# A change to a kernel

A Trainium2 kernel in Tile. Each change is traced through the code before it is run; then its result is given, and at the end why.

## The inputs

From the reference program:

~~~python
D_MODEL = 1024
BATCH = 1
SEQ = 1024
DEPTH = 2
N_REC_LAYERS = (DEPTH + 1) // 2
N_ATT_LAYERS = DEPTH // 2
D_A = D_MODEL // 2
A_HEADS = 4
A_BLOCK = D_A // A_HEADS
CONV_WIDTH = 4
CONV_PAD = (2, 1)
RGLRU_C = 8.0
D_B = D_MODEL // 2
B_HEADS = 4
B_DK = D_B // B_HEADS
B_DV = D_B // B_HEADS
CHUNK = 32
REC_IN = 2 * D_A + 5 * D_B
REC_SPLITS = (D_A, 2 * D_A, 2 * D_A + D_B, 2 * D_A + 2 * D_B, 2 * D_A + 3 * D_B, 2 * D_A + 4 * D_B)
HEAD_DIM = 64
N_Q_HEADS = D_MODEL // HEAD_DIM
N_KV_HEADS = 4
GROUP = N_Q_HEADS // N_KV_HEADS
WINDOW = 128
QBLOCK = 128
ROPE_THETA = 10000.0
QKV_OUT = (N_Q_HEADS + 2 * N_KV_HEADS) * HEAD_DIM
D_FF = 4 * D_MODEL
EPS = 1e-6
kernel_name = "hybrid_rglru_hgrn2_swa_encoder"
_first_inputs = setup_inputs
_narrow_inputs = setup_inputs
~~~

The reference program's inputs, by name, type and shape:

~~~text
x: float32 [1, 1024, 1024]
norm_g: float32 [2, 4, 1024]
rec_w_in: float32 [1, 1024, 3584]
rec_conv_w: float32 [1, 4, 512]
rec_conv_b: float32 [1, 512]
rg_w_r: float32 [1, 2, 4, 128, 128]
rg_b_r: float32 [1, 2, 512]
rg_w_i: float32 [1, 2, 4, 128, 128]
rg_b_i: float32 [1, 2, 512]
rg_lambda: float32 [1, 2, 512]
hgrn_lb_logits: float32 [2, 1, 512]
hgrn_norm_g: float32 [1, 512]
rec_w_out: float32 [1, 1024, 1024]
att_w_qkv: float32 [1, 1024, 1536]
att_sinks: float32 [1, 16]
att_w_o: float32 [1, 1024, 1024]
mlp_w1: float32 [2, 1024, 4096]
mlp_w2: float32 [2, 4096, 1024]
~~~

## The kernel

This version passes the check below. Parts that the changes do not touch are left out, as marked.

~~~python
from contextlib import ExitStack, contextmanager
import concourse.bass as bass
import concourse.tile as tile
from concourse import mybir
from concourse.masks import make_identity
from concourse._compat import with_exitstack
F32 = mybir.dt.float32
F32R = mybir.dt.float32r
BF16 = mybir.dt.bfloat16
U32 = mybir.dt.uint32
AF = mybir.ActivationFunctionType
ALU = mybir.AluOpType
AX = mybir.AxisListType
PSUM = bass.MemoryType.PSUM
DRAM = bass.MemoryType.DRAM
P = 128
D = 1024
S = 1024
KT = D // P
NB = S // P
DFF = 4 * D
EPS = 1e-6
DA = D // 2
DB = D // 2
HEADS = 4
HD = 64
NQ = 16
NKV = 4
GRP = NQ // NKV
TINY = 2.0 ** -60
ATT_ORDER = ("K00 Q010 Q000 K01 Q011 Q001 V00 !U00 !U01 !U02 V01 !U03 Q100 !U06 Q110 !U04 "
             "!U07 U05 Q101 !U11 !U12 !U10 !U13 Q111 Q200 U14 Q210 !U17 !U15 U16 Q201 Q211 "
             "K10 K11 V10 !U20 !U21 !U22 V11 !U23 Q300 Q310 !U24 !U26 !U27 !U32 !U33 !U30 "
             "!U25 Q301 Q311 !U31 !U34 !U35 !U36 U37")
REC_ORDER = ("X0 X1 L0 X2 A3 L1 X3 G0 L2 L3 V0 Q1 Q0 Z1 "
             "Z0 S0 z0 s0 z1 !O0 V1 S1 s1 Z3 Q2 G1 !O1 V2 "
             "Z2 G2 S2 z2 s2 !O2 z3 V3 Q3 S3 G3 s3 O3")
TABLES = {
    AF.Gelu_apprx_tanh: "gelu_apprx_tanh_and_others",
    AF.Sigmoid: "sigmoid_and_others",
    AF.Tanh: "sigmoid_and_others",
    AF.Exp: "natural_log_exp_and_others",
    AF.Ln: "natural_log_exp_and_others",
    AF.Sqrt: "sqrt_and_others",
}
@with_exitstack
def trunk_kernel(ctx, tc, x, norm_g, rec_w_in, rec_conv_w, rec_conv_b, rg_w_r, rg_b_r, rg_w_i,
                 rg_b_i, rg_lambda, hgrn_lb_logits, hgrn_norm_g, rec_w_out, att_w_qkv, att_sinks,
                 att_w_o, mlp_w1, mlp_w2, cos_t, sin_t, out):
    nc = tc.nc
    V, A, G, T, Y = nc.vector, nc.scalar, nc.gpsimd, nc.tensor, nc.sync
    cst = ctx.enter_context(tc.tile_pool(name="cst", bufs=1))
    xp = ctx.enter_context(tc.tile_pool(name="xp", bufs=8))
    yp = ctx.enter_context(tc.tile_pool(name="yp", bufs=8))
    wp = ctx.enter_context(tc.tile_pool(name="wp", bufs=2))
    dr = ctx.enter_context(tc.tile_pool(name="dr", bufs=1, space=DRAM))
    ident = cst.tile([P, P], F32, name="ident")
    make_identity(nc, ident)
    psum = ctx.enter_context(tc.tile_pool(name="psum", bufs=1, space=PSUM))
    mm_state = {"n": 0, "att": False}
    def mm_ps(tag="mm"):
        if tag == "mm":
            mm_state["n"] += 1
            tag = "m0" if mm_state["att"] else f"m{mm_state['n'] % 2}"
        elif tag == "s":
            tag = "m1"
        return psum.tile([P, 512], F32, tag=tag, name=tag, bufs=4 if tag == "aux" else 2)
    @contextmanager
    def phase(name, **kw):
        with tc.tile_pool(name=name, bufs=1, **kw) as pool:
            mm_state["att"] = name == "att"
            yield pool
    def split(hi, lo, src, eng=None):
        A.activation(hi, src, AF.Copy)
        (eng or V).tensor_tensor(lo, src, hi, op=ALU.subtract)
    def load_split(dram_view, shape, pool, tag, bufs):
        raw = wp.tile(shape, F32, tag="raw", name="raw")
        Y.dma_start(raw, dram_view)
        both = pool.tile(shape[:1] + [2] + shape[1:], F32R, tag=tag, name=tag + "hl", bufs=bufs)
        hi, lo = both[:, 0], both[:, 1]
        split(hi, lo, raw, G if mm_state.get('pool_lo') else None)
        return hi, lo
    ahead = {}
    def load_w1(w, c0):
        if (id(w.tensor), c0, w.offset) in ahead:
            return ahead.pop((id(w.tensor), c0, w.offset))
        return load_split(w[:, c0:c0 + P].rearrange("(k p) c -> p k c", p=P), [P, KT, P], wp, "w1", 3)
    def prefetch(jobs):
        for w, c0 in jobs:
            ahead[id(w.tensor), c0, w.offset] = load_w1(w, c0)
    def proj(xt, w, half, fine=False):
        xh, xl = xt
        wh, wl = w
        o = mm_ps()
        nw = 256 if fine else 512
        for c0 in range(0, 512, nw):
            n = 0
            for k in range(KT):
                for a, b in ((wh, xh), (wh, xl), (wl, xh)):
                    T.matmul(o[:, c0:c0 + nw], a[:, k, :], b[k // 4][half][:, k % 4, c0:c0 + nw],
                             start=(n == 0), stop=(n == 3 * KT - 1))
                    n += 1
        return o
    def run_slabs(xt, jobs, fine=False):
        for hf in range(2):
            for w, evac in jobs:
                evac(hf, proj(xt, w, hf, fine))
    def rsqrt_mean(pool, ss, n, cnt, tag, act):
        def small(t):
            return pool.tile([P, n], F32, tag=tag + t, name=t, bufs=3)
        ms, y, e, r = (small(t) for t in "myer")
        V.tensor_scalar(ms, ss, 1.0 / cnt, EPS, op0=ALU.mult, op1=ALU.add)
        act(y, ms, AF.Ln)
        act(y, y, AF.Exp, scale=-0.5)
        V.tensor_tensor(e, y, y, op=ALU.mult)
        V.tensor_tensor(e, e, ms, op=ALU.mult)
        V.tensor_scalar(e, e, -0.5, 1.5, op0=ALU.mult, op1=ALU.add)
        V.tensor_tensor(r, y, e, op=ALU.mult)
        return r
    def rsqrt_neg2(pool, src, tag, junk=None):
        def small(t):
            return pool.tile([P, 1], F32, tag=tag + t, name=t, bufs=3)
        if junk is None:
            junk = pool.tile([P, D], BF16, tag="junk", name="junk", bufs=1)
        ss, ms, sq, y, e, r = (small(t) for t in "amsyer")
        A.activation(junk, src, AF.Square, accum_out=ss)
        V.tensor_scalar(ms, ss, 1.0 / D, EPS, op0=ALU.mult, op1=ALU.add)
        mm_state["sqrt"] = A.activation(sq, ms, AF.Sqrt)
        V.reciprocal(y, sq)
        V.scalar_tensor_tensor(e, y, ms[:, 0:1], y, op0=ALU.mult, op1=ALU.mult)
        V.scalar_tensor_tensor(r, e, -3.0, y, op0=ALU.add, op1=ALU.mult)
        return r
    def x_tile(name, dt=F32R):
        return xp.tile([P, 4, 512], dt, tag="x", name=name)
    class Acts:
        def __init__(self, strassen):
            self.strassen = strassen
            self.h, self.l, self.f = ([[None, None], [None, None]] for _ in range(3))
        def __iter__(self):
            return iter((self.h, self.l))
        def blocks(self, sh):
            for i in range(2):
                if not (self.strassen and sh):
                    self.h[i][sh], self.l[i][sh] = x_tile(f"xh{i}{sh}"), x_tile(f"xl{i}{sh}")
                if self.strassen:
                    self.f[i][sh] = x_tile(f"xf{i}{sh}", F32)
    def load_g(pool, layer, j, bufs=2):
        g = pool.tile([P, D], F32, tag="g", name="g", bufs=bufs)
        Y.dma_start(g, norm_g[layer, j, :].partition_broadcast(P))
        V.tensor_scalar(g, g, -0.5, None, op0=ALU.mult)
        return g
    def normed(pool, hb, g, hg):
        r = rsqrt_neg2(pool, hb, "rp", hg)
        V.scalar_tensor_tensor(hg, hb, r[:, 0:1], g, op0=ALU.mult, op1=ALU.mult)
    def turned(hg, i):
        pt = mm_ps("aux")
        for k in range(4):
            T.transpose(pt[:, k * P:(k + 1) * P], hg[:, (4 * i + k) * P:(4 * i + k + 1) * P], ident)
        return pt.rearrange("p (k c) -> p k c", k=4)
    def block_cols(b):
        return slice((b % 4) * P, (b % 4) * P + P)
    def prep(hg, xt, b):
        sh, blk = b // 4, block_cols(b)
        if b % 4 == 0:
            xt.blocks(sh)
        for i in range(2):
            p4 = turned(hg, i)
            hi, lo = xt.h[i][sh][:, :, blk], xt.l[i][sh][:, :, blk]
            A.activation(hi, p4, AF.Copy)
            V.tensor_tensor(lo, p4, hi, op=ALU.subtract)
            if xt.strassen:
                A.activation(xt.f[i][sh][:, :, blk], p4, AF.Copy)
    def g2_block(b, hids, ws, evac):
        n3 = 3 * len(hids)
        for c in range(2):
            o = mm_ps()
            n = 0
            for (hh, hl), (wh, wl) in zip(hids, ws):
                for p_, q_ in ((hh, wh), (hh, wl), (hl, wh)):
                    T.matmul(o, p_[:, b * P:(b + 1) * P], q_[:, c * 512:(c + 1) * 512],
                             start=(n == 0), stop=(n == n3 - 1))
                    n += 1
            ins = evac(slice(c * 512, (c + 1) * 512), o)
        return ins
    def make_tail(pool, acc, h_src, h_dst, layer, j_post, nxt, nbuf, mb):
        g_post = load_g(pool, layer, j_post, 1 if nxt is None else 2)
        state = {}
        if nxt is not None:
            state["g"] = load_g(pool, *nxt)
            state["xt"] = Acts(nxt[1] == 2)
        def add_norm_last(b, after):
            m = acc[b]
            hb = pool.tile([P, D], F32, tag="hb", name="hb", bufs=nbuf)
            Y.dma_start(hb, h_src[b * P:(b + 1) * P, :])
            mg = pool.tile([P, D], F32, tag="mg", name="mg", bufs=mb)
            ss, ms, sq, y, e, r = (pool.tile([P, n], F32, tag="rt" + t, name=t, bufs=3)
                                   for t, n in zip("amsyer", (2, 1, 1, 1, 1, 1)))
            junk = pool.tile([P, D], BF16, tag="junk", name="junk", bufs=1)
            halves = (slice(0, 512), slice(512, 1024))
            for i, sl in enumerate(halves):
                A.activation(junk[:, sl], m[:, sl], AF.Square, accum_out=ss[:, i:i + 1])
                V.tensor_tensor(mg[:, sl], m[:, sl], g_post[:, sl], op=ALU.mult)
            V.tensor_tensor(ms, ss[:, 0:1], ss[:, 1:2], op=ALU.add)
            V.tensor_scalar(ms, ms, 1.0 / D, EPS, op0=ALU.mult, op1=ALU.add)
            A.activation(sq, ms, AF.Sqrt)
            V.reciprocal(y, sq)
            V.scalar_tensor_tensor(e, y, ms[:, 0:1], y, op0=ALU.mult, op1=ALU.mult)
            V.scalar_tensor_tensor(r, e, -3.0, y, op0=ALU.add, op1=ALU.mult)
            for sl in halves:
                ins = V.scalar_tensor_tensor(hb[:, sl], mg[:, sl], r[:, 0:1], hb[:, sl], op0=ALU.mult, op1=ALU.add)
                if after is not None:
                    tc.add_manual_dep(ins.ins, after.ins.name,
                                      mybir.DependencyInfo(mybir.DependencyClass.NoSync, mybir.DependencyReason.DATA),
                                      reason="evacuate the next block first")
                Y.dma_start(h_dst[b * P:(b + 1) * P, sl], hb[:, sl])
        def add_norm(b, after):
            if nxt is None:
                return add_norm_last(b, after)
            m = acc[b]
            hb = pool.tile([P, D], F32, tag="hb", name="hb", bufs=nbuf)
            Y.dma_start(hb, h_src[b * P:(b + 1) * P, :])
            mg = pool.tile([P, D], F32, tag="mg", name="mg", bufs=mb)
            G.tensor_tensor(mg, m, g_post, op=ALU.mult)
            r = rsqrt_neg2(pool, m, "rt")
            V.scalar_tensor_tensor(hb, mg, r[:, 0:1], hb, op0=ALU.mult, op1=ALU.add)
            Y.dma_start(h_dst[b * P:(b + 1) * P, :], hb)
            normed(pool, hb, state["g"], m)
        def turn(b):
            if nxt is not None:
                prep(acc[b], state["xt"], b)
        return add_norm, turn, state
    def out_proj(ys, w, h_src, h_dst, layer, nxt, pre):
        hid = {}
        def two(k):
            t = xp.tile([P, 2, S], F32R, tag="x", name=f"hx{k}")
            hid[k] = (t[:, 0, :], t[:, 1, :])
            split(*hid[k], ys[k])
        def load_wo(k, pool, tag, bufs):
            return load_split(w[k * P:(k + 1) * P, :], [P, D], pool, tag, bufs)
        def copy(sl, o):
            return A.activation(acc[b][:, sl], o, AF.Copy)
        def add(sl, o):
            return V.tensor_tensor(acc[b][:, sl], o, acc[b][:, sl], op=ALU.add)
        for k in range(4):
            two(k)
        acc = {b: yp.tile([P, D], F32, tag="y", name=f"acc{b}") for b in range(4, NB)}
# ... lines 247 to 249 left out
        with phase("op") as pool:
            for k in (4, 5):
                two(k)
            for k in (6, 7):
                hid[k] = tuple(pool.tile([P, S], F32R, tag="hid", name=f"hid{v}", bufs=4) for v in "hl")
                split(*hid[k], ys[k])
            ws += [load_wo(k, pool, "wo", 4) for k in range(4, KT)]
            acc.update({b: yp.tile([P, D], F32, tag="y", name=f"acc{b}") for b in range(4)})
# ... lines 258 to 276 left out
    hid_d = {2 * p + e: dr.tile([P, S], F32, name=f"hid{2 * p + e}") for p in (first_pair, *last_pairs) for e in range(2)}
    hs_d = [{i: dr.tile([len(ps), P, 512], F32, name=f"hs{c}_{i}") for i in range(1, 8)}
            for c, ps in enumerate(chunk_pairs)]
    place = {p: (c, p - ps[0]) for c, ps in enumerate(chunk_pairs) for p in ps}
    def mlp(xt, hgs, layer, h_src, h_dst, nxt, pre):
        w1, w2 = mlp_w1[layer], mlp_w2[layer]
        f32 = lambda t: t.bitcast(F32)
        def strassen_in(pool):
            raws, ops, sums = {}, {}, {}
            def load(p):
                if p < 2:
                    t = pool.tile([P, KT, 2 * P], F32, tag="x" + "hl"[p] + "_7", name="raw2")
                else:
                    t = xp.tile([P, KT, 2 * P], F32, tag="x", name="raw2")
                Y.dma_start(t, w1[:, 2 * p * P:2 * (p + 1) * P].rearrange("(k p) c -> p k c", p=P))
                raws[p] = [t[:, :, 0:P], t[:, :, P:2 * P]]
            def put(p, i, hl):
                ops[p, i] = hl
            def pre_a(p):
                wh, wl = load_w1(w1, 2 * p * P)
                put(p, 1, (wh[:, 0:4], wl[:, 0:4]))
                put(p, 2, (wh[:, 4:8], wl[:, 4:8]))
            def quarters(p):
                r1, r2 = raws[p]
                return r1[:, 0:4], r1[:, 4:8], r2[:, 0:4], r2[:, 4:8]
            def sums1(p):
                a11, a12, a21, a22 = quarters(p)
                t = wp.tile([P, 2, 4, P], F32, tag="raw", name="s12")
                sums[p, 5], sums[p, 6] = t[:, 0], t[:, 1]
                V.tensor_tensor(t[:, 0], a21, a22, op=ALU.add)
                V.tensor_tensor(t[:, 1], t[:, 0], a11, op=ALU.subtract)
            def sums2(p):
                a11, a12, a21, a22 = quarters(p)
                t = wp.tile([P, 4, P], F32, tag="raw", name="s4")
                sums[p, 3] = t
                V.tensor_tensor(t, a12, sums[p, 6], op=ALU.subtract)
                V.tensor_tensor(a21, a11, a21, op=ALU.subtract)
            def lead_sums(p):
                a11, a12, a21, a22 = quarters(p)
                t = wp.tile([P, 4, P], F32, tag="raw", name="s1")
                sums[p, 5], sums[p, 6], sums[p, 3] = t, a11, a12
                V.tensor_tensor(t, a21, a22, op=ALU.add)
                V.tensor_tensor(a21, a11, a21, op=ALU.subtract)
                V.tensor_tensor(a11, t, a11, op=ALU.subtract)
                V.tensor_tensor(a12, a12, a11, op=ALU.subtract)
            def half(p, e, i, j):
                t = wp.tile([P, 2, KT, P], F32R, tag="w1", name="w1hl", bufs=3)
                h, l = t[:, 0], t[:, 1]
                split(h, l, raws[p][e])
                put(p, i, (h[:, 0:4], l[:, 0:4]))
                put(p, j, (h[:, 4:8], l[:, 4:8]))
            def sum_op(p, i):
                t = pool.tile([P, 2, 4, P], F32R, tag="ws", name="ws", bufs=3)
                split(t[:, 0], t[:, 1], sums.pop((p, i)))
                put(p, i, (t[:, 0], t[:, 1]))
# ... lines 332 to 348 left out
            def act_tiles(i):
                acts[i] = tuple(pool.tile([P, 4, 512], F32R, tag=f"x{v}_{i}", name=f"x{v}_{i}") for v in "hl")
            b11, b21 = xt.f[0][0], xt.f[1][0]
            def turn_far(b):
                blk = block_cols(b)
                h3, l3 = (t[:, :, blk] for t in acts[3])
                p4 = turned(hgs[b], 0)
                V.tensor_tensor(t1[:, :, blk], p4, b11[:, :, blk], op=ALU.subtract)
                p4 = turned(hgs[b], 1)
                A.activation(h3, p4, AF.Copy)
                V.tensor_tensor(l3, p4, h3, op=ALU.subtract)
                V.tensor_tensor(t2[:, :, blk], p4, t1[:, :, blk], op=ALU.subtract)
            def product(o, p, i, first, last):
                (ah, al), (bh, bl) = ops.pop((p, i)), acts[i]
                n = 0
                for k in range(4):
                    for a, b in ((ah, bh), (ah, bl), (al, bh)):
                        T.matmul(o, a[:, k, :], b[:, k, :], start=(first and n == 0), stop=(n == 11),
                                 skip_group_check=not first)
                        n += 1
            banks, temps, outs = {}, {}, {}
            half_s = (slice(0, 512), slice(512, 1024))
            def relu2(p, h, s, src):
                c = outs[p][h][:, half_s[s]]
                A.activation(c, c if src is None else src, AF.Relu)
                A.activation(c, c, AF.Square)
            def p1(p):
                banks[p, "a"] = mm_ps("aux")
                product(banks[p, "a"], p, 1, True, False)
                t = temps[p] = yp.tile([P, S], F32, tag="y", name="u")
                A.activation(t[:, half_s[0]], banks[p, "a"], AF.Copy)
            def p2(p):
                product(banks[p, "a"], p, 2, False, True)
                outs[p] = [yp.tile([P, S], F32, tag="y", name="hid0")]
                relu2(p, 0, 0, banks.pop((p, "a")))
            def store(p):
# ... lines 385 to 393 left out
                s1, s2, s4 = u2, u3, yp.tile([P, 512], F32, tag="y", name="s4")
# ... lines 395 to 400 left out
            def side_by_side(p, i):
# ... lines 402 to 404 left out
                o = banks[p] if i == 4 else mm_ps({3: "m1", 5: "m0", 6: "aux", 7: "m1"}[i])
# ... lines 406 to 409 left out
                elif i == 5:
                    outs[p].append(yp.tile([P, S], F32, tag="y", name="hid1"))
# ... lines 412 to 425 left out
            def rest(p, slot):
# ... lines 427 to 437 left out
                elif slot == 4:
                    banks[p, "d"] = mm_ps("m1")
                    product(banks[p, "d"], p, 5, True, False)
                    outs[p].append(yp.tile([P, S], F32, tag="y", name="hid1"))
# ... lines 442 to 518 left out
        def plain(js, tiles, first, tail, fill):
            add_norm, turn = tail or (None, None)
            hs, ws = [tiles[j][0] for j in js], [tiles[j][1] for j in js]
            def evac(sl, o):
                dst = acc[b][:, sl]
                if first:
                    return A.activation(dst, o, AF.Copy)
                return V.tensor_tensor(dst, o, dst, op=ALU.add)
            for b in range(NB):
                ins = g2_block(b, hs, ws, evac)
                fill(b)
                if tail and b >= 1:
# ... lines 531 to 537 left out
        def split_in_place(h, l):
            A.activation(h, f32(l), AF.Copy)
            V.tensor_tensor(l, f32(l), h, op=ALU.subtract)
        def plain_hid(j, t):
            h, l = t[:, 0], t[:, 1]
            Y.dma_start(f32(l), hid_d[j])
            return h, l
        def plain_w2(j, t):
            raw = wp.tile([P, D], F32, tag="raw", name="raw")
            Y.dma_start(raw, w2[j * P:(j + 1) * P, :])
            split(t[:, 0], t[:, 1], raw)
            return t[:, 0], t[:, 1]
        def hl_tile(pool, tag, **kw):
            return pool.tile([P, 2, S], F32R, tag=tag, name=tag + "hl", **kw)
        ORDER = (1, 6, 2, 7, 5, 4, 3)
        def strassen_out(pool):
            qt = pool.tile([P, 4, 512], F32, tag="f", name="q", bufs=6)
            seq = [(c, i) for c in range(len(chunk_pairs)) for i in ORDER]
            src, ops = {}, {}
            def tile_n(where, tag, dt, name, n, **kw):
                return where.tile([P, 4, 512], dt, tag=tag, name=name, **kw)[:, 0:n]
            def fetch(k):
                c, i = seq[k]
                ps = chunk_pairs[c]
                n = len(ps)
                l = tile_n(xp, "x", F32R, "hidl", n)
                Y.dma_start(f32(l), hs_d[c][i].rearrange("n p c -> p n c"))
                ops[k] = [l]
                if i == 1:
                    rows = w2[2 * ps[0] * P:2 * (ps[-1] + 1) * P, :].rearrange("(n e p) d -> e p n d", e=2, p=P)
                    for name, e, d in (("11", 0, 0), ("12", 0, 1), ("22", 1, 1), ("21", 1, 0)):
                        t = src[c, name] = tile_n(pool, "f", F32, "b" + name, n, bufs=6)
                        Y.dma_start(t, rows[e][:, :, d * 512:(d + 1) * 512])
# ... lines 571 to 581 left out
                wh = tile_n(wp, "w1", F32R, "w2h", n, bufs=3)
# ... lines 583 to 596 left out
                    banks[key] = mm_ps(("m0", "m0", "m1", "m1")[m] if i in (1, 5) else "aux")
                o = banks[key]
                sl = slice(m * P, (m + 1) * P)
                n, last = 0, 3 * len(chunk_pairs[c]) - 1
                for j in range(len(chunk_pairs[c])):
                    for a_, b_ in ((h, wh), (h, wl), (l, wh)):
                        T.matmul(o, a_[:, j, sl], b_[:, j, :], start=(not more and n == 0), stop=(n == last),
                                 skip_group_check=more)
                        n += 1
                lo, hi = slice(0, 512), slice(512, 1024)
                dst = {1: qt[:, m, :], 6: qt[:, m, :], 2: acc[m][:, lo], 7: acc[4 + m][:, hi],
                       5: acc[4 + m][:, hi], 4: acc[4 + m][:, lo], 3: acc[m][:, hi]}[i]
                if i == 1 and c == 0:
                    A.activation(dst, o, AF.Copy)
                else:
                    V.tensor_tensor(dst, o, dst, op=ALU.add)
            def finish():
                for m in range(4):
                    q = qt[:, m, :]
                    V.tensor_tensor(acc[m][:, 512:1024], acc[m][:, 512:1024], q, op=ALU.add)
                for m in range(4):
                    t = acc[4 + m].rearrange("p (e c) -> p e c", e=2)
                    q = qt[:, m:m + 1, :].to_broadcast([P, 2, 512])
                    V.tensor_tensor(t, t, q, op=ALU.add)
            return seq, fetch, prep, group, finish
        with phase("mlp1", reuse_waits="tile") as pool:
            strassen_in(pool)
        with phase("mlp2", reuse_waits="tile") as pool:
            seq, fetch, prep, group, finish = strassen_out(pool)
            tiles = {}
            hids = {j: plain_hid(j, hl_tile(xp, "x")) for j in (0, 1)}
            for j in (0, 1):
                split_in_place(*hids[j])
                tiles[j] = hids[j], plain_w2(j, hl_tile(wp, "w1", bufs=3))
            fetch(0)
            fetch(1)
            acc += [yp.tile([P, D], F32, tag="y", name=f"acc{b}") for b in range(NB)]
            todo = {1: lambda: prep(0), 3: lambda: prep(1)}
            plain((0, 1), tiles, True, None, lambda b: todo.get(b, lambda: None)())
            add_norm, turn, st = make_tail(pool, acc, h_src, h_dst, layer, 3, nxt, 3, 2 if nxt is None else 1)
            js = [2 * p + e for p in last_pairs for e in range(2)]
            late = []
            def last_ops(j):
                hids[j] = plain_hid(j, hl_tile(pool, "f", bufs=6))
                split_in_place(*hids[j])
                i = js.index(j)
                tiles[j] = hids[j], plain_w2(j, hl_tile(wp, "w1", bufs=3) if i < 2 else hl_tile(pool, "f", bufs=6))
            for k in range(len(seq)):
                if k + 2 < len(seq):
                    fetch(k + 2)
                for m in range(4):
                    group(k, m)
                    if m == 1 and k + 2 < len(seq):
                        prep(k + 2)
                    if k == len(seq) - 2 and m in (1, 3):
                        last_ops(js[m // 2])
            finish()
            for j in js[2:]:
                last_ops(j)
            prefetch(pre)
            plain(js, tiles, False, (add_norm, turn), lambda b: None)
        return st.get("xt")
    def rec_mix(xt, r):
        w_in = rec_w_in[r]
        ys = [yp.tile([P, S], F32, tag="y", name=f"y{i}") for i in range(KT)]
        with phase("rec") as pool:
            def small(name, n):
                return pool.tile([P, n], F32, name=name)
            def h512(name, bufs=1):
                return pool.tile([P, 512], F32, tag=name, name=name, bufs=bufs)
            def t4(name, bufs=1, shape=(P, S)):
                return pool.tile(list(shape), F32, tag=name, name=name, bufs=bufs)
            conv_w = small("conv_w", 16)
            for j in range(4):
                Y.dma_start(conv_w[:, 4 * j:4 * j + 4], rec_conv_w[r, j, :].rearrange("(b p) -> p b", p=P))
            conv_b = small("conv_b", 4)
            Y.dma_start(conv_b, rec_conv_b[r].rearrange("(b p) -> p b", p=P))
            br, bi, lam = small("br", 8), small("bi", 8), small("lam", 8)
            for t, src in ((br, rg_b_r), (bi, rg_b_i), (lam, rg_lambda)):
                for d in range(2):
                    Y.dma_start(t[:, 4 * d:4 * d + 4], src[r, d, :].rearrange("(b p) -> p b", p=P))
            ng = small("ng", 4)
            Y.dma_start(ng, hgrn_norm_g[r].rearrange("(b p) -> p b", p=P))
            cl, ncl, cl2 = small("cl", 8), small("ncl", 8), small("cl2", 8)
            t0, t1, t2, z2, acc_ = small("t0", 8), small("t1", 8), small("t2", 8), small("z2", 8), small("ac", 8)
            V.tensor_scalar(t0, lam, -1.0, None, op0=ALU.mult)
            V.tensor_tensor(t1, lam, t0, op=ALU.min)
            A.activation(t1, t1, AF.Exp)
            V.tensor_scalar(t2, t1, 2.0, None, op0=ALU.add)
            V.reciprocal(t2, t2)
            V.tensor_tensor(t1, t1, t2, op=ALU.mult)
            V.tensor_tensor(z2, t1, t1, op=ALU.mult)
            V.memset(acc_, 1.0 / 17.0)
            for k in range(15, 0, -2):
                V.tensor_tensor(acc_, acc_, z2, op=ALU.mult)
                V.tensor_scalar(acc_, acc_, 1.0 / k, None, op0=ALU.add)
            V.tensor_tensor(acc_, acc_, t1, op=ALU.mult)
            V.tensor_scalar(t0, t0, 0.0, None, op0=ALU.max)
            V.scalar_tensor_tensor(t0, acc_, 2.0, t0, op0=ALU.mult, op1=ALU.add)
            V.tensor_scalar(cl, t0, -8.0, None, op0=ALU.mult)
            V.tensor_scalar(ncl, t0, 8.0, None, op0=ALU.mult)
            V.tensor_scalar(cl2, t0, -16.0, None, op0=ALU.mult)
            nl = hgrn_lb_logits.shape[1]
            lg = [small(f"lg{l}", 8) for l in range(nl)]
            for l in range(nl):
                for d in range(2):
                    Y.dma_start(lg[l][:, 4 * d:4 * d + 4], hgrn_lb_logits[d, l, :].rearrange("(b p) -> p b", p=P))
            mx, den, lb, omlb = small("mx", 8), small("den", 8), small("lb", 8), small("omlb", 8)
            V.tensor_copy(mx, lg[0])
            for l in range(1, nl):
                V.tensor_tensor(mx, mx, lg[l], op=ALU.max)
            for l in range(nl):
                V.tensor_tensor(lg[l], lg[l], mx, op=ALU.subtract)
                A.activation(lg[l], lg[l], AF.Exp)
            V.tensor_copy(den, lg[0])
            for l in range(1, nl):
                V.tensor_tensor(den, den, lg[l], op=ALU.add)
            V.reciprocal(den, den)
            V.tensor_tensor(lb, lg[0], den, op=ALU.mult)
            V.tensor_copy(mx, lb)
            for l in range(1, r + 1):
                V.tensor_tensor(lg[l], lg[l], den, op=ALU.mult)
                V.tensor_tensor(lb, lb, lg[l], op=ALU.add)
            V.tensor_tensor(lb, lb, mx, op=ALU.subtract)
            V.tensor_scalar(omlb, lb, -1.0, 1.0, op0=ALU.mult, op1=ALU.add)
            msk = []
            for d in range(2):
                m = pool.tile([P, P], F32, name=f"msk{d}")
                sgn = 1 if d == 0 else -1
                V.memset(m, 1.0)
                G.affine_select(out=m, in_=m, pattern=[[sgn, P]], compare_op=ALU.is_ge, fill=0.0,
                                base=0, channel_multiplier=-sgn)
                msk.append(m.bitcast(U32))
            att_t = {}
            for d in range(2):
                for hf in range(2):
                    a_ = pool.tile([P, 4, P], F32, name=f"att{d}{hf}")
                    V.memset(a_, 0.0)
                    att_t[d, hf] = a_
            chain = [mm_state["sqrt"]]
            now = [None]
            def link(ins):
                if chain:
                    tc.add_manual_dep(ins.ins, chain[-1].ins.name,
                                      mybir.DependencyInfo(mybir.DependencyClass.NoSync, mybir.DependencyReason.DATA),
                                      reason="activation table order")
                chain.append(ins)
            def tab(out_, in_, func, **kw):
                if TABLES[func] != now[0]:
                    now[0] = TABLES[func]
                    link(A.preload_act_table_set(now[0]))
                link(A.activation(out_, in_, func, **kw))
            halves = [slice(0, 512), slice(512, 1024)]
            def rg_lru(hb, xa):
                wg = pool.tile([P, 2, 2, P], F32, tag="wg", name="wg", bufs=1)
                Y.dma_start(wg[:, 0], rg_w_r[r, :, hb].rearrange("d i j -> i d j"))
                Y.dma_start(wg[:, 1], rg_w_i[r, :, hb].rearrange("d i j -> i d j"))
                xc = t4("v_n")
                w = lambda j: conv_w[:, 4 * j + hb:4 * j + hb + 1]
                V.tensor_scalar(xc, xa, w(2), conv_b[:, hb:hb + 1], op0=ALU.mult, op1=ALU.add)
                for j, o, i in ((0, slice(2, S), slice(0, S - 2)), (1, slice(1, S), slice(0, S - 1)),
                                (3, slice(0, S - 1), slice(1, S))):
                    V.scalar_tensor_tensor(xc[:, o], xa[:, i], w(j), xc[:, o], op0=ALU.mult, op1=ALU.add)
                xh, xl = (pool.tile([P, S], F32R, tag=f"st{v}", name=f"xc{v}", bufs=1) for v in range(2))
                V.tensor_copy(xh, xc)
                V.tensor_tensor(xl, xc, xh, op=ALU.subtract)
                gh, gl = (pool.tile([P, 2, 2, P], F32R, tag=t, name=t, bufs=1) for t in ("kd", "kt"))
                V.tensor_copy(gh, wg)
                V.tensor_tensor(gl, wg, gh, op=ALU.subtract)
                order = [(0, 0), (0, 1), (1, 1), (1, 0)]
                rts, its, ths = {}, {}, {}
                for d, hf in order:
                    c = 4 * d + hb
                    pr, pi = mm_ps("aux"), mm_ps("aux")
                    for i, o in enumerate((pr, pi)):
                        for n, (a_, b_) in enumerate(((gh, xh), (gh, xl), (gl, xh))):
                            T.matmul(o, a_[:, i, d, :], b_[:, halves[hf]], start=(n == 0), stop=(n == 2))
                    rts[d, hf], its[d, hf], ths[d, hf] = h512("sp", 4), h512("km", 4), h512("g2", 4)
                    tab(rts[d, hf], pr, AF.Sigmoid, bias=br[:, c:c + 1])
                    tab(its[d, hf], pi, AF.Sigmoid, bias=bi[:, c:c + 1])
                    tab(ths[d, hf], rts[d, hf], AF.Tanh, scale=ncl[:, c:c + 1])
                    G.tensor_tensor(its[d, hf], its[d, hf], xc[:, halves[hf]], op=ALU.mult)
                for d, hf in order:
                    c = 4 * d + hb
                    e2 = h512("e3")
                    tab(rts[d, hf], rts[d, hf], AF.Exp, scale=cl[:, c:c + 1])
                    V.tensor_tensor(e2, rts[d, hf], rts[d, hf], op=ALU.mult)
                    V.scalar_tensor_tensor(ths[d, hf], e2, 1.0, ths[d, hf], op0=ALU.add, op1=ALU.mult)
                hs = [t4("qs0"), t4("qs1")]
                for i, (d, hf) in enumerate(order):
                    th, at, it, h, sl = ths[d, hf], rts[d, hf], its[d, hf], hs[d], halves[hf]
                    tab(th, th, AF.Sqrt)
                    V.tensor_tensor(it, it, th, op=ALU.mult)
                    if d == 0:
                        init = 0.0 if i % 2 == 0 else h[:, 511:512]
                        V.tensor_tensor_scan(h[:, sl], at, it, initial=init, op0=ALU.mult, op1=ALU.add)
                    else:
                        init = 0.0 if i % 2 == 0 else h[:, 512:513]
                        V.tensor_tensor_scan(h[:, sl][:, ::-1], at[:, ::-1], it[:, ::-1], initial=init,
                                             op0=ALU.mult, op1=ALU.add)
                G.tensor_tensor(hs[0], hs[0], hs[1], op=ALU.add)
                V.tensor_tensor(ys[hb], ys[hb], hs[0], op=ALU.mult)
            def hg_f(c, zps):
                sp, km = h512("sp", 4), h512("km", 4)
                tab(sp, zps, AF.Sigmoid)
                V.tensor_scalar(sp, sp, omlb[:, c:c + 1], lb[:, c:c + 1], op0=ALU.mult, op1=ALU.add)
                V.tensor_scalar(km, sp, -1.0, 1.0, op0=ALU.mult, op1=ALU.add)
                g2 = h512("g2", 4)
                V.tensor_scalar(g2, sp, 1.0 / TINY, 1.0, op0=ALU.mult, op1=ALU.min)
                V.tensor_scalar(sp, sp, TINY, None, op0=ALU.max)
                return sp, km, g2
            def hg_cum(d, sp, g2):
                tab(sp, sp, AF.Ln)
                tab(g2, g2, AF.Ln)
                for s in range(8):
                    u = slice(s * 64, s * 64 + 64)
                    a_, b_ = sp[:, u], g2[:, u]
                    if d:
                        a_, b_ = a_[:, ::-1], b_[:, ::-1]
                    V.tensor_tensor_scan(a_, a_, b_, initial=0.0, op0=ALU.add, op1=ALU.add)
            def hg_dir(d, hf, cc, km, g2, q, v_n, qs, s_all):
                f, l = (0, 1) if d == 0 else (1, 0)
                sl = halves[hf]
                last, mid = (63, 31) if d == 0 else (0, 32)
                c3 = cc.rearrange("p (s t) -> p s t", t=64)
                tb = c3[:, :, last:last + 1].to_broadcast([P, 8, 64])
                mb = c3[:, :, mid:mid + 1].to_broadcast([P, 8, 64])
                e1, d1, e3, e4 = cc, g2, h512("e3"), h512("e4")
                V.tensor_tensor(d1.rearrange("p (s t) -> p s t", t=64), tb, c3, op=ALU.subtract)
                V.tensor_tensor(e3.rearrange("p (s t) -> p s t", t=64), c3, mb, op=ALU.subtract)
                tab(e1, cc, AF.Exp)
                tab(d1, d1, AF.Exp)
                tab(e4, e3, AF.Exp, scale=-1.0)
                tab(e3, e3, AF.Exp)
                v4 = lambda t_: t_.rearrange("p (n s t) -> p n s t", s=2, t=64)
                e14, d14, q4, km4 = v4(e1), v4(d1), v4(q[:, sl]), v4(km)
                lk = pool.tile([P, 2, 4, 64], F32, tag="lk", name="lk", bufs=1)
                q64l, k64f = lk[:, 0], lk[:, 1]
                kd = h512("kd")
                qs4, kd4 = v4(qs[:, sl]), v4(kd)
                et = lambda sub: e14[:, :, sub, last:last + 1].to_broadcast([P, 4, 64])
                V.tensor_tensor(qs4[:, :, f, :], q4[:, :, f, :], e14[:, :, f, :], op=ALU.mult)
                V.tensor_tensor(q64l, q4[:, :, l, :], e14[:, :, l, :], op=ALU.mult)
                V.tensor_tensor(qs4[:, :, l, :], q64l, et(f), op=ALU.mult)
                V.tensor_tensor(kd4[:, :, l, :], km4[:, :, l, :], d14[:, :, l, :], op=ALU.mult)
                V.tensor_tensor(k64f, km4[:, :, f, :], d14[:, :, f, :], op=ALU.mult)
                V.tensor_tensor(kd4[:, :, f, :], k64f, et(l), op=ALU.mult)
                V.tensor_tensor(e3, e3, q[:, sl], op=ALU.mult)
                V.tensor_tensor(e4, e4, km, op=ALU.mult)
                dec = pool.tile([P, 4], F32, tag="dec", name="dec", bufs=4)
                V.tensor_tensor(dec, e14[:, :, 0, last], e14[:, :, 1, last], op=ALU.mult)
                pa = mm_ps("aux")
                for n in range(4):
                    o = n * P
                    T.matmul(pa[:, o:o + P], e4[:, o:o + P], e3[:, o:o + P], start=True, stop=True)
                for n in range(4):
                    ll = slice(n * P + 64 * l, n * P + 64 * l + 64)
                    T.matmul(pa[64 * f:64 * f + 64, ll], k64f[:, n, :], q64l[:, n, :], start=True, stop=True)
                at = att_t[d, hf]
                V.copy_predicated(at, msk[d].rearrange("p (o c) -> p o c", o=1).to_broadcast([P, 4, P]),
                                  pa.rearrange("p (n c) -> p n c", n=4))
                pk = mm_ps("aux")
                for n in range(4):
                    T.transpose(pk[:, n * P:(n + 1) * P], kd[:, n * P:(n + 1) * P], ident)
                kt = h512("kt")
                A.activation(kt, pk, AF.Copy)
                pu = mm_ps("aux")
                order = range(4) if d == 0 else range(3, -1, -1)
                for n in order:
                    T.matmul(pu[:, n * P:(n + 1) * P], kt[:, n * P:(n + 1) * P], v_n[:, 4 * hf + n, :],
                             start=True, stop=True)
                for n in order:
                    nb = 4 * hf + n
                    nx = nb + 1 if d == 0 else nb - 1
                    if not 0 <= nx < NB:
                        continue
                    if nb == (0 if d == 0 else NB - 1):
                        V.tensor_copy(s_all[:, nx, :], pu[:, n * P:(n + 1) * P])
                    else:
                        V.scalar_tensor_tensor(s_all[:, nx, :], s_all[:, nb, :], dec[:, n:n + 1],
                                               pu[:, n * P:(n + 1) * P], op0=ALU.mult, op1=ALU.add)
            order = [(0, 0), (0, 1), (1, 1), (1, 0)]
            col = lambda j, hd: 2 * DA + j * DB + hd * P
            qs_, vs_, fs, dirs = {}, {}, {}, {}
            def do_q(hd):
                q = qs_[hd] = t4("q", 2)
                def evac(hf, o):
                    A.activation(q[:, halves[hf]], o, AF.Copy)
                run_slabs(xt, [(load_w1(w_in, col(0, hd)), evac)])
            def do_v(hd):
                v_n = vs_[hd] = t4("v_n", 1, (P, NB, P))
                def evac(hf, o):
                    vt = h512("vt", 2)
                    A.activation(vt, o, AF.Copy)
                    pv = mm_ps("aux")
                    for n in range(4):
                        T.transpose(pv[:, n * P:(n + 1) * P], vt[:, n * P:(n + 1) * P], ident)
                    A.activation(v_n[:, 4 * hf:4 * hf + 4, :], pv.rearrange("p (n c) -> p n c", n=4), AF.Copy)
                run_slabs(xt, [(load_w1(w_in, col(3, hd)), evac)])
            def stage1(hd, d):
                w = load_w1(w_in, col(1 + d, hd))
                hfs = (0, 1) if d == 0 else (1, 0)
                for hf in hfs:
                    fs[hd, d, hf] = hg_f(4 * d + hd, proj(xt, w, hf))
                for hf in hfs:
                    hg_cum(d, fs[hd, d, hf][0], fs[hd, d, hf][2])
            def stage2(hd, d):
                dirs[hd, d] = t4(f"qs{d}"), t4(f"st{d}", 1, (P, NB, P))
                for hf in ((0, 1) if d == 0 else (1, 0)):
                    hg_dir(d, hf, *fs.pop((hd, d, hf)), qs_[hd], vs_[hd], *dirs[hd, d])
            def o_final(hd):
                y, v_n = ys[HEADS + hd], vs_[hd]
                for hf in range(2):
                    po = mm_ps("aux")
                    both = h512("vt", 2)
                    V.tensor_tensor(both.rearrange("p (n c) -> p n c", n=4), att_t[0, hf], att_t[1, hf], op=ALU.add)
                    for n in range(4):
                        nb = 4 * hf + n
                        o = po[:, n * P:(n + 1) * P]
                        terms = [(both[:, n * P:(n + 1) * P], v_n[:, nb, :])]
                        for d in range(2):
                            qs, st = dirs[hd, d]
                            if nb != (0 if d == 0 else NB - 1):
                                terms.append((qs[:, nb * P:(nb + 1) * P], st[:, nb, :]))
                        for i, (a_, b_) in enumerate(terms):
                            T.matmul(o, a_, b_, start=(i == 0), stop=(i == len(terms) - 1))
                    sq = h512("kt")
                    A.activation(sq, po, AF.Square)
                    ss = pool.tile([P, 4], F32, tag="oss", name="oss", bufs=2)
                    V.tensor_reduce(ss, sq.rearrange("p (n c) -> p n c", n=4), op=ALU.add, axis=AX.X)
                    rr = rsqrt_mean(pool, ss, 4, P, "ro", tab)
                    V.tensor_tensor(sq.rearrange("p (n c) -> p n c", n=4), po.rearrange("p (n c) -> p n c", n=4),
                                    rr.rearrange("p (n o) -> p n o", o=1).to_broadcast([P, 4, P]), op=ALU.mult)
                    pt = mm_ps("aux")
                    for n in range(4):
                        T.transpose(pt[:, n * P:(n + 1) * P], sq[:, n * P:(n + 1) * P], ident)
                    yh = y[:, halves[hf]]
                    V.scalar_tensor_tensor(yh, pt, ng[:, hd:hd + 1], yh, op0=ALU.mult, op1=ALU.mult)
            def gate_a(i):
                def evac(hf, o):
                    tab(ys[i][:, halves[hf]], o, AF.Gelu_apprx_tanh)
                return load_w1(w_in, DA + i * P), evac
            def gate_b(hd):
                def evac(hf, o):
                    yh = ys[HEADS + hd][:, halves[hf]]
                    tab(yh, o, AF.Sigmoid)
                    V.tensor_tensor(yh, o, yh, op=ALU.mult)
                run_slabs(xt, [(load_w1(w_in, col(4, hd)), evac)])
            def do_xa(hb):
                xa = t4("q", 2)
                def evac(hf, o):
                    A.activation(xa[:, halves[hf]], o, AF.Copy)
                run_slabs(xt, [(load_w1(w_in, hb * P), evac)])
                return xa
            run_slabs(xt, [gate_a(i) for i in range(3)], True)
            xas = {}
            steps = {
                "A": lambda i: run_slabs(xt, [gate_a(i)]),
                "X": lambda i: xas.update({i: do_xa(i)}),
                "L": lambda i: rg_lru(i, xas.pop(i)),
                "Q": do_q,
                "V": do_v,
                "G": gate_b,
                "Z": lambda i: stage1(i, 0),
                "z": lambda i: stage1(i, 1),
                "S": lambda i: stage2(i, 0),
                "s": lambda i: stage2(i, 1),
                "O": o_final,
            }
            for st in REC_ORDER.split():
                if st[0] == "!":
                    with tc.high_priority():
                        steps[st[1]](int(st[2]))
                else:
                    steps[st[0]](int(st[1]))
        return ys
    def attention(xt, a):
        w_qkv = att_w_qkv[a]
        ys = [yp.tile([P, S], F32, tag="y", name=f"y{i}") for i in range(KT)]
        with phase("att") as pool:
            cos, sin = pool.tile([P, S], F32, name="cos"), pool.tile([P, S], F32, name="sin")
            Y.dma_start(cos, cos_t)
            Y.dma_start(sin, sin_t)
            mask = pool.tile([P, 384], BF16, name="mask")
# ... lines 981 to 985 left out
            sink, nsink = pool.tile([P, NQ], F32, name="sink"), pool.tile([P, NQ], F32, name="nsink")
            Y.dma_start(sink, att_sinks[a].partition_broadcast(P))
            V.tensor_scalar(nsink, sink, -1.0, None, op0=ALU.mult)
            def h512(name, bufs=2):
                return pool.tile([P, 512], F32, tag=name, name=name, bufs=bufs)
            def slab(c0, put):
                def evac(hf, o):
                    sl = slice(hf * 512, hf * 512 + 512)
                    qf, rot = h512("qf"), h512("rot", 2)
                    A.activation(qf, o, AF.Copy)
                    for i, j in ((0, 1), (1, 0), (2, 3), (3, 2)):
                        Y.dma_start(rot[32 * i:32 * i + 32, :], qf[32 * j:32 * j + 32, :])
                    V.tensor_tensor(qf, qf, cos[:, sl], op=ALU.mult)
                    G.tensor_tensor(rot, rot, sin[:, sl], op=ALU.mult)
                    (G if mm_state.get('pool_lo') else V).tensor_tensor(qf, qf, rot, op=ALU.add)
                    put(hf, sl, qf)
                return load_w1(w_qkv, c0), evac
            lo64, hi64 = slice(0, 64), slice(64, 128)
            kh, kl, vs = {}, {}, {}
            def put_k(pair):
                def f(hf, sl, r):
                    for e in range(2):
                        g = 2 * pair + e
                        src, oth = (lo64, hi64) if e == 0 else (hi64, lo64)
                        A.activation(kh[g][src, sl], r[src, :], AF.Copy)
                        V.tensor_tensor(kl[g][src, sl], r[src, :], kh[g][src, sl], op=ALU.subtract)
                        Y.dma_start(kl[g][oth, sl].bitcast(F32), kl[g][src, sl].bitcast(F32))
                        Y.dma_start(kh[g][oth, sl].bitcast(F32), kh[g][src, sl].bitcast(F32))
                return f
            def t4r(name, bufs):
                return pool.tile([P, S], F32R, tag=name, name=name, bufs=bufs)
            def put_q(g, e0):
                def f(hf, sl, r):
                    for e in range(2):
                        src, oth = (lo64, hi64) if e == 0 else (hi64, lo64)
                        t = qst[g, hf, e0 + e]
                        A.activation(t[src, :], r[src, :], AF.Copy)
                        (G if g else V).tensor_tensor(t[oth, :], r[src, :], t[src, :], op=ALU.subtract)
                return f
            def do_v(pair):
                for e in range(2):
                    vs[2 * pair + e] = pool.tile([P, NB, P], F32R, tag="vs", name="vs", bufs=2)
                def evac(hf, o):
                    vt = h512("qf")
                    A.activation(vt, o, AF.Copy)
                    pv = mm_ps("aux")
                    for n in range(4):
                        T.transpose(pv[:, n * P:(n + 1) * P], vt[:, n * P:(n + 1) * P], ident)
                    pv4 = pv.rearrange("p (n e c) -> p n e c", n=4, e=2)
                    for e in range(2):
                        t = vs[2 * pair + e][:, 4 * hf:4 * hf + 4, :]
                        A.activation(t[:, :, 0:64], pv4[:, :, e, :], AF.Copy)
                        V.tensor_tensor(t[:, :, 64:128], pv4[:, :, e, :], t[:, :, 0:64], op=ALU.subtract)
                return load_w1(w_qkv, (NQ + NKV) * HD + pair * P), evac
            qst = {}
            def new_qst(g, hf):
                for j in range(GRP):
                    qst[g, hf, j] = pool.tile([P, 512], F32R, tag="qst", name="qst", bufs=8)
            def new_kv(pair):
                for e in range(2):
                    kh[2 * pair + e] = t4r("kh", 2)
                    kl[2 * pair + e] = t4r("kl", 2)
            def k_job(pair):
                return slab(NQ * HD + pair * P, put_k(pair))
            def unit(g, n):
# ... lines 1051 to 1054 left out
                nm = pool.tile([P, GRP], F32, tag="nm", name="nm", bufs=2)
                sm = pool.tile([P, GRP, 3 * P + 1], F32, tag="sm", name="sm", bufs=2)
# ... lines 1057 to 1066 left out
                den = pool.tile([P, GRP], F32, tag="den", name="den", bufs=2)
# ... lines 1068 to 1072 left out
                for kc in range(nk):
# ... lines 1074 to 1076 left out
                    ph = pool.tile([P, 512], F32R, tag="ph", name="ph", bufs=2)
                    pl = pool.tile([P, 512], F32R, tag="pl", name="pl", bufs=2)
# ... lines 1079 to 1085 left out
                ph_ = pool.tile([64, 512], F32, tag="po", name="posb", bufs=1)
# ... lines 1087 to 1092 left out
            def start_job(key):
                kind, i = key[0], int(key[1])
                if kind == "K":
                    new_kv(i)
                    return k_job(i)
                if kind == "V":
                    return do_v(i)
                s2 = int(key[2])
                return slab(i * GRP * HD + s2 * P, put_q(i, 2 * s2))
# ... lines 1102 to 1123 left out
    hd_ = [x[0]] + [dr.tile([S, D], F32, name=f"hres{i}") for i in range(n_sub - 1)] + [out[0]]
    def first_slabs(layer):
        if layer >= depth:
            return []
        if layer % 2 == 0:
            return [(rec_w_in[layer // 2], DA + i * P) for i in range(3)]
        return [(att_w_qkv[layer // 2], c) for c in (NQ * HD, 0, P)]
    with phase("pre") as pool:
# ... lines 1132 to 1134 left out
        def load_x(b):
            hbs.append(pool.tile([P, D], F32, tag="hb", name="hb", bufs=NB))
            Y.dma_start(hbs[b], x[0, b * P:(b + 1) * P, :])
# ... lines 1138 to 1141 left out
        for b in range(NB):
            hg = pool.tile([P, D], F32, tag="hg", name="hg", bufs=4)
# ... lines 1144 to 1160 left out
_INS = ['x', 'norm_g', 'rec_w_in', 'rec_conv_w', 'rec_conv_b', 'rg_w_r', 'rg_b_r', 'rg_w_i', 'rg_b_i',
        'rg_lambda', 'hgrn_lb_logits', 'hgrn_norm_g', 'rec_w_out', 'att_w_qkv', 'att_sinks', 'att_w_o',
        'mlp_w1', 'mlp_w2']
_OUTS = [((1, 1024, 1024), 'float32')]
def _rope_tables(np):
    half = HD // 2
    pos = np.arange(S, dtype=np.float32)
    inv = np.float32(10000.0) ** (-np.arange(0, HD, 2, dtype=np.float32) / np.float32(HD))
    ang = pos[None, :] * inv.astype(np.float32)[:, None]
    c, s = np.cos(ang).astype(np.float32), np.sin(ang).astype(np.float32)
    cos = np.concatenate([c, c, c, c], axis=0)
    sin = np.concatenate([-s, s, -s, s], axis=0)
    return np.ascontiguousarray(cos), np.ascontiguousarray(sin)
def kernel(**inputs):
# ... lines 1175 to 1183 left out
    for name, a in feeds:
        arrays[f"in_{name}_dram"] = a
        args.append(nc.dram_tensor(f"in_{name}_dram", a.shape, _mybir.dt.from_np(a.dtype), kind="ExternalInput").ap())
    for i, (shape, dtype) in enumerate(_OUTS):
        dt = _mybir.dt.from_np(_np.dtype(dtype))
        args.append(nc.dram_tensor(f"out_{i}_dram", shape, dt, kind="ExternalOutput").ap())
# ... lines 1190 to 1194 left out
~~~

## The check

Each version is built for the chip and then run in the instruction-level simulator with its race detector on. The run must end, and the outputs must be finite and agree with the reference within bounds. A version can fail by a data race, a semaphore race, a deadlock, NaN or inf, wrong values, a read of memory that it has not written, or a refusal by the build. The simulator fills memory that was never written with NaN and refuses most reads of bytes that still belong to an earlier tile. Tile gives a tile its slot at its first write; tiles of one tag take their slots in the order in which the code first writes them, while other ready work may be reordered; a deadlock over slots is found when the kernel is built. The race detector takes semaphore waits and drains, with what follows from them, as order. Queue order serves between TensorE's matmuls and transposes, except in the row-tile case below; on another engine it does not order a compute instruction's write after an earlier compute instruction's read, whatever the distance. It also counts as data races, when nothing orders them, two engines on one PSUM bank and 32-partition quadrant, reads included; two matmuls from different row tiles of one tiling mode into one bank and quadrant; and two Pool instructions in which different Q7 cores both read or both write the same 16 partitions, the cores being counted from each operand's start partition. A wait on an engine's compute instruction covers its earlier compute instructions. Most reads of SBUF or PSUM bytes last written under another tensor's name are refused, padding included.

## Change 1, to the kernel above

~~~diff
--- before.py
+++ after.py
@@ -32,7 +32,7 @@
              "!U07 U05 Q101 !U11 !U12 !U10 !U13 Q111 Q200 U14 Q210 !U17 !U15 U16 Q201 Q211 "
              "K10 K11 V10 !U20 !U21 !U22 V11 !U23 Q300 Q310 !U24 !U26 !U27 !U32 !U33 !U30 "
              "!U25 Q301 Q311 !U31 !U34 !U35 !U36 U37")
-REC_ORDER = ("X0 X1 L0 X2 A3 L1 X3 G0 L2 L3 V0 Q1 Q0 Z1 "
+REC_ORDER = ("X0 X1 L0 X2 A3 X3 L1 G0 L2 V0 L3 Q1 Q0 Z1 "
              "Z0 S0 z0 s0 z1 !O0 V1 S1 s1 Z3 Q2 G1 !O1 V2 "
              "Z2 G2 S2 z2 s2 !O2 z3 V3 Q3 S3 G3 s3 O3")
 TABLES = {
~~~

### Trace

1. The diff has one hunk, in the string `REC_ORDER`. Two moves: `L1 X3` becomes `X3 L1`, and `L2 L3 V0` becomes `L2 V0 L3`. No tile, shape, index or engine changes. The order of first writes changes in tag "q" (`xa = t4("q", 2)`, `q = qs_[hd] = t4("q", 2)`) and in tag "v_n" (`xc = t4("v_n")` with bufs=1, `v_n = vs_[hd] = t4("v_n", 1, (P, NB, P))`). PSUM tags m0/m1 and aux, and the `chain` of table activations, see the steps in the new order.

2. Names first: does every step still find its key? `steps["L"]` does `xas.pop(i)`. X1 precedes L1, X3 precedes L3, and V0 precedes S0, so each key exists when Python reaches it.

3. First move, tag "q" with two slots. X0 takes slot 0, X1 takes slot 1. L0 reads xa0 in four Vector conv instructions, then X2 takes slot 0. In the new order X3 is written next, while xa1 is unread by L1. Does X3 lock up? Its first write is `A.activation(xa[:, halves[hf]], o, AF.Copy)`, which waits for slot 1, that is, for L1's conv reads of xa1.

4. L1's conv starts with `V.tensor_scalar(xc, xa, w(2), conv_b[:, hb:hb + 1], ...)`. It needs xa1, conv_w, conv_b and the one "v_n" slot, free once L0 has finished with its xc. None of these comes from X3. X3's evacuation is a plain `A.activation`, not `tab`, so it is not in `chain` and holds back no linked activation.

5. X3's two products sit in one m0 and one m1 tile until the evacuation; each tag has two buffers, and rg_lru uses only "aux". L1's conv is ready work that may go ahead, so X3 gets slot 1 afterwards. The first move costs overlap but closes no cycle.

6. Second move, tag "v_n" with one slot. First writes now run xc0, xc1, xc2, v_n of V0, xc3, v_n of V1, and so on. V0's evacuation `A.activation(v_n[:, 4 * hf:4 * hf + 4, :], ...)` takes the slot when L2's last read of xc2 is done. xc3 must come after it and needs v_n0 to be released.

7. Who reads v_n0 last? In S0 and s0, `T.matmul(pu[...], kt[...], v_n[:, 4 * hf + n, :], ...)`; in O0, `terms = [(both[:, n * P:(n + 1) * P], v_n[:, nb, :])]`. So xc3 waits for S0, s0 and O0. Does any of these need L3?

8. By tag "q": xa2 in slot 0, xa3 in slot 1, then Q1 takes slot 0 after L2. Q0 needs slot 1, held by xa3 until L3's conv reads it into xc3. The other slot holds q1, read by S1 and s1; they need v_n1, which by tag order follows xc3. S0 reads `qs_[hd]` for head 0, for example `V.tensor_tensor(e3, e3, q[:, sl], op=ALU.mult)`. The ring is: xc3 waits for O0's release of v_n0; O0 waits for S0; S0 waits for q0; q0 waits for xa3's release; that waits for xc3.

9. A second ring by tag "qs0", one buffer: L3's `hs = [t4("qs0"), t4("qs1")]` is first written before S0's `dirs[hd, d] = t4(f"qs{d}"), ...`. L3's scan takes `it`, made by `G.tensor_tensor(its[d, hf], its[d, hf], xc[:, halves[hf]], ...)`, so it needs xc3. S0's qs0 tile therefore waits for L3, and L3 waits for S0 through v_n0.

10. Can reordering escape? `tc.high_priority()` on O0 changes priority, not dependencies; first writes in one tag keep code order. In the old order xc3 was written and released before V0, so neither ring existed.

11. Weighing: the first move closes, and PSUM and data values add no earlier fault. The second move makes two circular slot waits that hold on every schedule. The forecast is a deadlock over slots, found when the kernel is built.

Verdict before the run: it deadlocks (chance of passing: 3 in 100).

### Result

The version deadlocked.

~~~text
DeadlockException: Deadlock detected!
Tile hx0_4056 (needed by I-4057, InstActivation from kernel.py::74) is waiting for a slot of tag 'x' of pool 'xp' (bufs=8); all of that tag's slots are held by xh00_139, xh01_278, xh10_141, xh11_280, xl00_140, xl01_279, xl10_142, xl11_281.
Tile v_n_1540 (needed by I-1541, InstTensorScalarPtr from kernel.py::756) is waiting for a slot of tag 'v_n' (without tag= or offset=, a tile's tag is its name) of pool 'rec' (bufs=1); all of that tag's slots are held by v_n_1465.
Tile q_1706 (needed by I-1737, InstActivation from kernel.py::884) is waiting for a slot of tag 'q' (without tag= or offset=, a tile's tag is its name) of pool 'rec' (bufs=2); all of that tag's slots are held by q_1126, q_1648.
Tile m1_1862 (needed by I-1863, InstMatmult from kernel.py::100) is waiting for a slot of tag 'm1' (without tag= or offset=, a tile's tag is its name) of pool 'psum' (bufs=2); all of that tag's slots are held by m1_1712, m1_1769.
Tile m0_1896 (needed by I-1897, InstMatmult from kernel.py::100) is waiting for a slot of tag 'm0' (without tag= or offset=, a tile's tag is its name) of pool 'psum' (bufs=2); all of that tag's slots are held by m0_1738, m0_1803.
Tile w1hl_2397 (needed by I-2398, InstActivation from kernel.py::74) is waiting for a slot of tag 'w1' of pool 'wp' (bufs=3); all of that tag's slots are held by w1hl_1859, w1hl_2045, w1hl_2231.
Tile raw_2746 (needed by I-2747, InstDMACopy from kernel.py::78) is waiting for a slot of tag 'raw' (without tag= or offset=, a tile's tag is its name) of pool 'wp' (bufs=2); all of that tag's slots are held by raw_2395, raw_2652.
If the tiles on a line above must be live at the same time, raise bufs= for their tag or give some of them another tag.
  line 1190, in kernel: with _tile.TileContext(nc) as tc:
~~~

## Trying a fix

Steps 6 to 8 found it: v_n_1540 is L3's xc, v_n_1465 is V0's `v_n`, q_1706 is Q0's tile. xc needs a slot that V0 does not hold; "qs1" serves in turn, without the 4 KiB that a new tag would take.

~~~diff
--- before.py
+++ after.py
@@ -752,5 +752,5 @@
                 Y.dma_start(wg[:, 0], rg_w_r[r, :, hb].rearrange("d i j -> i d j"))
                 Y.dma_start(wg[:, 1], rg_w_i[r, :, hb].rearrange("d i j -> i d j"))
-                xc = t4("v_n")
+                xc = t4("qs1")
                 w = lambda j: conv_w[:, 4 * j + hb:4 * j + hb + 1]
                 V.tensor_scalar(xc, xa, w(2), conv_b[:, hb:hb + 1], op0=ALU.mult, op1=ALU.add)
~~~

L3's xc no longer waits for V0, so xa3 is released, Q0 gets its slot and S0 follows L3. The new risk is tag "qs1": each xc precedes its own `hs[1]`. Every read of xc feeds the gates or `its`, none needs `hs[1]`, and the next xc waits only for the `hs` sum. Size and slot count stay unchanged. A second ring among the reordered steps is the remaining, small doubt. Chance of passing: 91 in 100.

The patched version passed the check.

The run confirms that the fault is cured for the check, with both moves of the change kept; nothing was run on a chip. `V0` still precedes `L3`, but xc3 no longer waits for v_n0. Given up is an overlap: from L1 on, a step's xc waits for the previous step's `hs` sum, where in "v_n", before the change, it waited only for the last reads of the previous xc.

## Why change 1 failed

The rule comes from the check's text: tiles of one tag are first written in code order, and a slot is given at first write. With one slot, no reader on the way to the earlier tile's release may need the later tile. Before the change `L2 L3 V0` let xc3 be written and released before V0 took the slot, and nothing that L3 needs comes from head 0's S and O steps.

On a chip. The build stops while the instructions are being ordered, so no program exists and nothing reaches a chip.

The trace in hindsight. The forecast was right, and steps 6 to 8 decided it. Step 1 is false in part: the order of first writes in tag "q" does not change, being X0, X1, X2, X3, Q1, Q0 before and after, since no moved L or V step writes that tag. The orders in m0/m1 and in `chain` do not change either, since the L steps take no m0 or m1 tile and X3 and V0 link nothing. Only "v_n" and "aux", of the tags step 1 names, see a new order, and the later steps do not rest on that slip. The lost overlap of step 5 does not follow from its slot wait: xa3 waits for L1's conv reads of xa1 in both orders.

The doubt about the first move is settled: the patched version keeps `X3 L1` and passes. The second ring of step 9, by "qs0", follows from the code, but the message does not list that tag. In the patched version S0's qs0 tile still comes after L3's, yet L3 no longer waits for S0, so that ring is open too. The trace left out a further ring, Z0's sigmoids placed behind L3's in `chain`; it opens in the same way.

To carry over. When a change reorders steps that share a tag, list the first writes of that tag in code order. For each tile that must wait for a slot, follow all that the readers of the tiles holding the slots still wait for: their other inputs, slots of other tags and manual ordering edges such as `chain`. If no holder can be released without the waiting tile, the build deadlocks.
